# A change to a kernel

A Trainium2 kernel in Tile. Each change is traced through the code before it is run; then its result is given, and at the end why.

## The inputs

From the reference program:

~~~python
D_MODEL = 1024
BATCH = 1
SEQ = 1024
DEPTH = 1
D_INNER = 2 * D_MODEL
D_ATTN = D_INNER // 2
D_SSM = D_INNER - D_ATTN
SB_HEAD_DIM = 64
SB_HEADS = D_ATTN // SB_HEAD_DIM
SSM_HEAD_DIM = 64
SSM_HEADS = D_SSM // SSM_HEAD_DIM
SSM_GROUPS = 2
SSM_STATE = 128
CONV_WIDTH = 4
SSD_CHUNK = 128
Q_BLOCK = 128
NORM_EPS = 1e-6
D_XBC = D_SSM + 2 * SSM_GROUPS * SSM_STATE
D_PROJ = 4 * D_ATTN + D_XBC + SSM_HEADS + D_SSM
DT_MIN = 1e-3
DT_MAX = 1e-1
kernel_name = "hybrid_stickbreak_ssd_layer"
_drawn_inputs = setup_inputs
def setup_inputs(seed: int = 0) -> dict:
    key = jax.random.key(seed)
    ks = jax.random.split(key, 16)
    f = jnp.float32
    nrm = jax.random.normal
    x = nrm(ks[0], (BATCH, SEQ, D_MODEL), f)
    c = nrm(ks[1], (BATCH, D_MODEL), f)
    w_ada = nrm(ks[2], (DEPTH, D_MODEL, 3 * D_MODEL), f) * D_MODEL ** -0.5
    b_ada = 0.02 * nrm(ks[3], (DEPTH, 3 * D_MODEL), f)
    norm_in_gain = 1.0 + 0.1 * nrm(ks[4], (DEPTH, D_MODEL), f)
    w_in = nrm(ks[5], (DEPTH, D_MODEL, D_PROJ), f) * D_MODEL ** -0.5
    conv_w = nrm(ks[6], (DEPTH, CONV_WIDTH, D_XBC), f) * CONV_WIDTH ** -0.5
    conv_b = 0.02 * nrm(ks[7], (DEPTH, D_XBC), f)
    dt0 = jnp.exp(jax.random.uniform(ks[8], (DEPTH, SSM_HEADS), f, math.log(DT_MIN), math.log(DT_MAX)))
    dt_bias = dt0 + jnp.log(-jnp.expm1(-dt0))
    a_log = jnp.log(jax.random.uniform(ks[9], (DEPTH, SSM_HEADS), f, 1.0, 16.0))
    d_skip = 1.0 + 0.1 * nrm(ks[10], (DEPTH, SSM_HEADS), f)
    sb_norm_gain = 1.0 + 0.1 * nrm(ks[11], (DEPTH, D_ATTN), f)
    ssm_norm_gain = 1.0 + 0.1 * nrm(ks[12], (DEPTH, D_SSM), f)
    w_out = nrm(ks[13], (DEPTH, D_INNER, D_MODEL), f) * D_INNER ** -0.5
    norm_f_gain = 1.0 + 0.1 * nrm(ks[14], (D_MODEL,), f)
    return {"x": x, "c": c, "w_ada": w_ada, "b_ada": b_ada, "norm_in_gain": norm_in_gain,
            "w_in": w_in, "conv_w": conv_w, "conv_b": conv_b, "dt_bias": dt_bias,
            "a_log": a_log, "d_skip": d_skip, "sb_norm_gain": sb_norm_gain,
            "ssm_norm_gain": ssm_norm_gain, "w_out": w_out, "norm_f_gain": norm_f_gain}
def setup_inputs(seed=0):
    import zlib
    import numpy as np
    out = dict(_drawn_inputs(seed))
    spreads = {}
    factors = {'conv_b': 7.982, 'd_skip': 4.35}
    for name, (base, spread) in spreads.items():
        noise = np.random.default_rng([zlib.crc32(name.encode()), seed]).standard_normal(out[name].shape)
        drawn = base * np.exp(spread * noise) if base else spread * noise
        out[name] = jnp.asarray(drawn.astype(out[name].dtype))
    for name, factor in factors.items():
        out[name] = (out[name] * factor).astype(out[name].dtype)
    return out
~~~

## The kernel

This version passes the check below. Parts that the changes do not touch are left out, as marked.

~~~python
from contextlib import ExitStack
import concourse.bass as bass
import concourse.tile as tile
from concourse import mybir
from concourse.masks import make_identity
from concourse._compat import with_exitstack
F32 = mybir.dt.float32
F32R = mybir.dt.float32r
AF = mybir.ActivationFunctionType
ALU = mybir.AluOpType
AX = mybir.AxisListType
P = 128
S = 1024
D = 1024
KT = 8
TB = 8
HALF = 512
DP = 6672
EPS = 1e-6
C_Q, C_K, C_V, C_Z, C_XBC, C_DT, C_ZS = 0, 1024, 2048, 3072, 4096, 5632, 5648
@with_exitstack
def hybrid_layer_kernel(
    ctx: ExitStack,
    tc: tile.TileContext,
    x: bass.AP,
    c: bass.AP,
    w_ada: bass.AP,
    b_ada: bass.AP,
    norm_in_gain: bass.AP,
    w_in: bass.AP,
    conv_w: bass.AP,
    conv_b: bass.AP,
    dt_bias: bass.AP,
    a_log: bass.AP,
    d_skip: bass.AP,
    sb_norm_gain: bass.AP,
    ssm_norm_gain: bass.AP,
    w_out: bass.AP,
    norm_f_gain: bass.AP,
# ... lines 40 to 49 stand in the diff
    sp = ctx.enter_context(tc.tile_pool(name="sp", bufs=2))
    dr = ctx.enter_context(tc.tile_pool(name="dr", bufs=1, space=bass.MemoryType.DRAM))
    pj = ctx.enter_context(tc.tile_pool(name="pj", bufs=2, space=bass.MemoryType.PSUM))
    pz = ctx.enter_context(tc.tile_pool(name="pz", bufs=4, space=bass.MemoryType.PSUM))
    pt = ctx.enter_context(tc.tile_pool(name="pt", bufs=1, space=bass.MemoryType.PSUM))
    pv = ctx.enter_context(tc.tile_pool(name="pv", bufs=1, space=bass.MemoryType.PSUM))
    uid = [0]
    def mk(pool, tag, shape, dtype=F32, bufs=None):
        uid[0] += 1
        kw = {} if bufs is None else {"bufs": bufs}
        return pool.tile(shape, dtype, tag=tag, name=f"{tag}_{uid[0]}", **kw)
    def const(name, shape, dtype=F32):
        return cp.tile(shape, dtype, tag=name, name=name)
    def big(dtype=F32):
        return mk(sp, "big", [P, S], dtype, bufs=8)
    def duo(dtype=F32):
        return mk(sp, "be", [P, 2, S], dtype, bufs=4)
    def bank(pool, tag):
        return mk(pool, tag, [P, HALF])
    rows = mk(sp, "cbm", [P, 2, P], bufs=2)[:, 0, :]
    SP.dma_start(rows[0:8, :], c.rearrange("o (k p) -> (o k) p", p=P))
    SP.dma_start(rows[8:24, :], b_ada[:, 0:2048].rearrange("o (k p) -> (o k) p", p=P))
    SP.dma_start(rows[24:32, :], norm_in_gain.rearrange("o (k p) -> (o k) p", p=P))
    ident = const("ident", [P, P])
    make_identity(nc, ident)
    ones = const("ones", [P, P])
# ... lines 76 to 81 left out
    cols = const("cols", [P, P])
    V.tensor_copy(cols[:, 0:32], pr[:, :32])
    cact = const("cact", [P, 8])
# ... lines 85 to 89 left out
        G.affine_select(out=tri, in_=ones, compare_op=ALU.is_ge, fill=0.0, base=0,
                        pattern=[[1, P]], channel_multiplier=-1)
        tmp4 = mk(sp, "st", [P, 4, P], bufs=2)
        trigt = tmp4[:, 0, :]
        G.affine_select(out=trigt, in_=ones, compare_op=ALU.is_gt, fill=0.0, base=0,
                        pattern=[[-1, P]], channel_multiplier=1)
# ... lines 96 to 123 left out
    def run(gen):
        for _ in gen:
            pass
    def chain(*gens):
        for g_ in gens:
            yield from g_
    def weave(*parts, until_first=False):
        live = [[g_, tot, 0.0] for g_, tot in parts]
        head = live[0]
        while live if not until_first else head in live:
            it = min(live, key=lambda z: z[2] / z[1])
            try:
                it[2] += next(it[0])
            except StopIteration:
                live.remove(it)
    h_hi, h_lo = [None] * KT, [None] * KT
    def wtile(dtype, tag):
        return mk(wp, tag, [P, 544], dtype, bufs={"raw": 2, "whi": 4, "wlo": 4}[tag])
    def split(raw, n, lo_eng=None):
        hi, lo = wtile(F32R, "whi")[:, :n], wtile(F32R, "wlo")[:, :n]
        if pinned[0]:
            V.tensor_copy(hi, raw[:, :n])
        else:
# ... lines 147 to 164 stand in the diff
        for n, (w, h) in enumerate(((whi, h_hi[k]), (whi, h_lo[k]), (wlo, h_hi[k]))):
# ... lines 166 to 193 stand in the diff
            for k in range(KT):
                whi, wlo, ws = wts[k]
# ... lines 196 to 201 stand in the diff
                A.copy(v_tiles[j][:, i * P:(i + 1) * P], ps[:, j * P:(j + 1) * P])
            if with_dt:
                V.tensor_tensor(dt_raw[:, i, :], ps[:, 256:272], dtb, op=ALU.add)
            yield 1.4
    def v_alloc():
        return [mk(sp, "v", [P, S], bufs=3) for _ in range(2)]
    xt = [None] * TB
    ssq = const("ssq", [P, TB])
    rstd = const("rstd", [P, TB])
    shc = const("shc", [P, 8])
    gsc = const("gsc", [P, 8])
    ind = const("ind", [P, 1])
    V.tensor_reduce(ind, ident.rearrange("p (q r) -> p q r", r=32)[:, :, 0], axis=AX.X, op=ALU.add)
    cact32 = mk(sp, "st", [P, KT, 32], bufs=2)
    V.tensor_copy(cact32, cact.unsqueeze(2).broadcast_to([P, KT, 32]))
    def load_x(i):
        xt[i] = big()
        SP.dma_start(xt[i], x[0, i * P:(i + 1) * P, :])
    def load_ada(k):
        pair = []
        for s in range(2):
# ... lines 223 to 243 left out
    for col, tag in ((10, "raw"), (8, "wlo")):
# ... lines 245 to 274 left out
    def modulate(k, hb):
        if hb == 0:
            h_hi[k] = hp.tile([P, S], F32R, tag=f"hh{k}", name=f"hh{k}")
            h_lo[k] = hp.tile([P, S], F32R, tag=f"hl{k}", name=f"hl{k}")
        ptt = bank(pt, "pt") if n_mod[0] % 2 else bank(pz, "pz")
# ... lines 280 to 282 left out
        sl = slice(hb * HALF, (hb + 1) * HALF)
        n_mod[0] += 1
        hf = hfs[:, n_mod[0] // 2 % 2, n_mod[0] % 2 * HALF:(n_mod[0] % 2 + 1) * HALF]
        A.activation(hf, ptt, AF.Identity, scale=gsc[:, k:k + 1], bias=shc[:, k:k + 1])
        V.tensor_copy(h_hi[k][:, sl], hf)
        (G if hb else V).tensor_tensor(h_lo[k][:, sl], hf, h_hi[k][:, sl].bitcast(F32), op=ALU.subtract)
    def mm_h(k, hb):
        ws = slice(k * P, (k + 1) * P)
        sl = slice(hb * HALF, (hb + 1) * HALF)
# ... lines 292 to 302 left out
    for n in range(2):
        whi, wlo = mk(sp, "sq", [P, S], F32R, bufs=2), wlos[:, n]
        for g, raw in enumerate(first[n]):
# ... lines 306 to 352 left out
        th = mk(sp, "th", [P, S], bufs=1)
        A.activation(th, dst, AF.Tanh)
        V.scalar_tensor_tensor(dst, th, 1.0, dst, op0=ALU.add, op1=ALU.mult)
    def conv_tile(j, dst):
        box = []
        def evac(b, ps):
# ... lines 359 to 363 left out
    u_d = dr.tile([KT, P, S], F32, tag="u_d", name="u_d")
    y_d = dr.tile([KT, P, S], F32, tag="y_d", name="y_d")
    sq_s = mk(sp, "sq", [P, S], bufs=2)
    xs = [None] * 8
# ... lines 368 to 370 left out
    for j, ps, dst in ((10, ps_c, Cg[0]), (8, ps_b, Bg[0])):
# ... lines 372 to 379 left out
    def xs_tiles(js):
        for j in js:
            xs[j] = big()
            yield from conv_tile(j, xs[j])
    def bc_tiles(g):
        Cg[g] = mk(sp, "bc", [P, S], bufs=4)
        yield from conv_tile(10 + g, Cg[g])
        Bg[g] = mk(sp, "bc", [P, S], bufs=4)
        yield from conv_tile(8 + g, Bg[g])
# ... lines 389 to 395 left out
    V.tensor_tensor(ex, ex, den, op=ALU.mult)
    usq = den
    V.tensor_tensor(usq, ex, ex, op=ALU.mult)
# ... lines 399 to 402 left out
        V.tensor_tensor(ser, ser, usq, op=ALU.mult)
        V.tensor_scalar_add(ser, ser, 1.0 / (2 * n + 1))
    V.tensor_tensor(ser, ser, ex, op=ALU.mult)
    dt_t = const("dt_t", [P, TB, 16])
    dt_tf = dt_t.rearrange("p i h -> p (i h)")
    V.tensor_scalar(dt_tf, dt_f, 0.0, None, op0=ALU.max)
    V.scalar_tensor_tensor(dt_tf, ser, 2.0, dt_tf, op0=ALU.mult, op1=ALU.add)
    ld = tmp3[:, 1, :].rearrange("p (i h) -> p i h", h=16)
    ldf = ld.rearrange("p i h -> p (i h)")
    V.tensor_tensor(ld, dt_t, aneg.unsqueeze(1).broadcast_to([P, TB, 16]), op=ALU.mult)
# ... lines 413 to 424 left out
    def ssd_group(g):
# ... lines 426 to 428 left out
        for ch in range(TB):
# ... lines 430 to 471 left out
            if ch < TB - 1:
                G.tensor_tensor(xd[:, 1], xd[:, 0],
                                dte[:, ch, hs].unsqueeze(2).broadcast_to([P, 8, 64]), op=ALU.mult)
                pst = bank(pv, "pv")
                K(T.matmul(pst, cbm[:, 1, :], xd[:, 1].rearrange("p h r -> p (h r)"), start=True, stop=True))
                nst = mk(sp, "st", [P, 8, 64], bufs=2)
                psv = pst.rearrange("p (h r) -> p h r", r=64)
                if ch == 0:
                    V.tensor_copy(nst, psv)
                else:
                    V.tensor_tensor(nst, st, cd.unsqueeze(2).broadcast_to([P, 8, 64]), op=ALU.mult)
                    V.tensor_tensor(nst, nst, psv, op=ALU.add)
                st = nst
            yield 3.4
    def gate_ssm(j):
        box = []
        def evac(b, ps):
            if b == 0:
                box.append(mk(sp, "th", [P, S], bufs=1))
            th, sl = box[0], slice(b * HALF, (b + 1) * HALF)
            A.activation(th[:, sl], ps, AF.Tanh, scale=0.5)
            V.scalar_tensor_tensor(th[:, sl], th[:, sl], 1.0, ps, op0=ALU.add, op1=ALU.mult)
            V.tensor_tensor(xs[j][:, sl], xs[j][:, sl], th[:, sl], op=ALU.mult)
        yield from inproj_f(C_ZS + j * P, evac)
# ... lines 496 to 506 stand in the diff
            K(T.matmul(pr_[:, i:i + 1], sq[:, i * P:(i + 1) * P], ones[:, 0:1], start=True, stop=True))
        r = const(name, [P, TB])
# ... lines 509 to 521 stand in the diff
            if b == 0:
                parts.extend((big(F32R), big(F32R)))
            hi, lo = parts[-2:]
            sl = slice(b * HALF, (b + 1) * HALF)
            A.copy(hi[:, sl], ps)
            V.tensor_tensor(lo[:, sl], ps, hi[:, sl].bitcast(F32), op=ALU.subtract)
        for base in (C_Q, C_K):
            yield from inproj_f(base + p * P, evac)
        box[p] = parts
    zgs = {}
    def zgate_evac(p):
        def evac(b, ps):
# ... lines 534 to 542 stand in the diff
    GROUPS = {7: ((7, 0, 512), (7, 512, 512)), 6: ((6, 0, 512), (6, 512, 384)),
              5: ((5, 0, 384), (5, 384, 384)), 4: ((4, 0, 384), (4, 384, 256)),
              3: ((3, 0, 512), (2, 0, 384)), 1: ((1, 0, 256), (0, 0, 128))}
# ... lines 546 to 733 stand in the diff
        vs[p], vs[p + 1] = tl
        yield from inproj_v(p // 2, False, tl, None)
# ... lines 736 to 808 stand in the diff
            for k in range(KT):
                yh, yl = yt[k // 4]
# ... lines 811 to 819 stand in the diff
            if n == 0:
                V.tensor_tensor(r[:, sl], r[:, sl], gf_b[:, sl], op=ALU.mult)
            if n == 1:
                V.tensor_tensor(part[:, 0:1], part[:, 0:1], part[:, 1:2], op=ALU.add)
        V.tensor_tensor(fi, part[:, 0:1], part[:, 2:3], op=ALU.add)
        A.activation(fi, fi, AF.Sqrt, scale=1.0 / D, bias=eps_t[:, 0:1])
        V.reciprocal(fi, fi)
        A.activation(r[:, :HALF], r[:, :HALF], AF.Copy, scale=fi)
        V.scalar_tensor_tensor(r[:, HALF:], r[:, HALF:], fi, gf_b[:, HALF:], op0=ALU.mult, op1=ALU.mult)
        for b in range(2):
            sl = slice(b * HALF, (b + 1) * HALF)
            SP.dma_start(out[0, i * P:(i + 1) * P, sl], r[:, sl])
_INS = ["x", "c", "w_ada", "b_ada", "norm_in_gain", "w_in", "conv_w", "conv_b", "dt_bias", "a_log",
        "d_skip", "sb_norm_gain", "ssm_norm_gain", "w_out", "norm_f_gain"]
_OUTS = [((1, S, D), "float32")]
def kernel(**inputs):
    import numpy as _np
    import concourse.bacc as _bacc
    import concourse.tile as _tile
    from concourse import mybir as _mybir
    from concourse.bass_utils import run_bass_kernel_spmd as _run
    nc = _bacc.Bacc("TRN2", target_bir_lowering=False, num_devices=1)
    arrays, args = {}, []
    for name in _INS:
        a = _np.ascontiguousarray(inputs[name])
        arrays[f"in_{name}_dram"] = a
        args.append(nc.dram_tensor(f"in_{name}_dram", a.shape, _mybir.dt.from_np(a.dtype), kind="ExternalInput").ap())
    for i, (shape, dtype) in enumerate(_OUTS):
        dt = _mybir.dt.from_np(_np.dtype(dtype))
        args.append(nc.dram_tensor(f"out_{i}_dram", shape, dt, kind="ExternalOutput").ap())
# ... lines 850 to 852 left out
    got = tuple(r.results[0][f"out_{i}_dram"] for i in range(len(_OUTS)))
    return got[0]
~~~

## The check

Each version is built for the chip and then run in the instruction-level simulator with its race detector on. The run must end, and the outputs must be finite and agree with the reference within bounds. A version can fail by a data race, a semaphore race, a deadlock, NaN or inf, wrong values, a read of memory that it has not written, or a refusal by the build. The simulator fills memory that was never written with NaN and refuses most reads of bytes that still belong to an earlier tile. Tile gives a tile its slot at its first write; tiles of one tag take their slots in the order in which the code first writes them, while other ready work may be reordered; a deadlock over slots is found when the kernel is built. The race detector takes semaphore waits and drains, with what follows from them, as order. Queue order serves between TensorE's matmuls and transposes, except in the row-tile case below; on another engine it does not order a compute instruction's write after an earlier compute instruction's read, whatever the distance. It also counts as data races, when nothing orders them, two engines on one PSUM bank and 32-partition quadrant, reads included; two matmuls from different row tiles of one tiling mode into one bank and quadrant; and two Pool instructions in which different Q7 cores both read or both write the same 16 partitions, the cores being counted from each operand's start partition. A wait on an engine's compute instruction covers its earlier compute instructions. Most reads of SBUF or PSUM bytes last written under another tensor's name are refused, padding included.

## Change 1, to the kernel above

~~~diff
--- before.py
+++ after.py
@@ -40,10 +40,17 @@
     out: bass.AP,
 ):
     nc = tc.nc
-    V, A, G, T, SP = nc.vector, nc.scalar, nc.gpsimd, nc.tensor, nc.sync
     pinned = [False]
     def K(ins):
         return tc.keep_in_program_order(ins) if pinned[0] else ins
+    class Engine:
+        def __init__(self, eng):
+            self.eng = eng
+        def __getattr__(self, name):
+            op = getattr(self.eng, name)
+            return lambda *args, **kw: K(op(*args, **kw))
+    V, A, G, SP = Engine(nc.vector), Engine(nc.scalar), Engine(nc.gpsimd), Engine(nc.sync)
+    T = nc.tensor
     cp = ctx.enter_context(tc.tile_pool(name="cp", bufs=1))
     hp = ctx.enter_context(tc.tile_pool(name="hp", bufs=1))
     wp = ctx.enter_context(tc.tile_pool(name="wp", bufs=2))
@@ -147,18 +154,68 @@
             A.copy(hi, raw[:, :n])
         (lo_eng or G).tensor_tensor(lo, raw[:, :n], hi.bitcast(F32), op=ALU.subtract)
         return hi, lo
-    last_w = [None]
     def load_f(col, tag="raw"):
-        halves = []
-        for g in range(2):
-            raw = wtile(F32, tag)[:, :HALF]
-            last_w[0] = SP.dma_start(raw.rearrange("p (k f) -> p k f", f=P),
-                                     w_in[0][g * HALF:(g + 1) * HALF, col:col + P]
-                                     .rearrange("(k p) f -> p k f", p=P))
-            halves.append(raw)
-        return halves
+        return [load_piece(("f", col, g), tag) for g in range(2)]
     def split_f(halves):
         return [split(raw, HALF) for raw in halves]
+    pieces, ready, raws = [], [], []
+    at = {"split": 0, "wide": 0, "done": 0}
+    row = {}
+    def load_piece(piece, tag="raw"):
+        kind, a, g = piece[0], piece[1], piece[2]
+        raw = wtile(F32, tag)
+        if kind == "f":
+            src = w_in[0][g * HALF:(g + 1) * HALF, a:a + P].rearrange("(k p) f -> p k f", p=P)
+            SP.dma_start(raw[:, :HALF].rearrange("p (k f) -> p k f", f=P), src)
+        elif kind == "v":
+            src = w_in[0][2 * g * P:2 * (g + 1) * P, C_V + a * 256:C_V + (a + 1) * 256]
+            SP.dma_start(raw[:, :HALF].rearrange("p (k f) -> p k f", f=256),
+                         src.rearrange("(k p) f -> p k f", p=P))
+        elif kind == "g":
+            SP.dma_start(raw[:, :HALF], w_ada[0][a * P:(a + 1) * P, 2048 + g * HALF:2048 + (g + 1) * HALF])
+        elif kind == "b":
+            SP.dma_start(raw[0:1, :HALF], b_ada[:, 2048 + g * HALF:2048 + (g + 1) * HALF])
+        else:
+            src = piece[3][4 * g:4 * g + 4, :, a * P:(a + 1) * P]
+            SP.dma_start(raw[:, :HALF].rearrange("p (k t) -> p k t", t=P), src.rearrange("k p t -> p k t"))
+        return raw[:, :HALF]
+    def ahead():
+        n = at["split"]
+        while len(raws) < min(len(pieces), n + 2):
+            raws.append(load_piece(pieces[len(raws)]))
+        if n == len(pieces):
+            return False
+        kind, a, g = pieces[n][0], pieces[n][1], pieces[n][2]
+        raw = raws[n]
+        if kind in "gb":
+            sl = slice(g * HALF, (g + 1) * HALF)
+            if kind == "b":
+                gate = row["sum"][0:1, sl]
+                V.tensor_tensor(gate, gate, raw[0:1, :], op=ALU.add)
+            elif a == 0:
+                if g == 0:
+                    row["sum"] = mk(sp, "sq", [P, S], bufs=2)
+                V.tensor_scalar_mul(row["sum"][:, sl], raw, cact[:, 0:1])
+            else:
+                V.scalar_tensor_tensor(row["sum"][:, sl], raw, cact[:, a:a + 1], row["sum"][:, sl],
+                                       op0=ALU.mult, op1=ALU.add)
+        else:
+            if at["wide"] - at["done"] == 4:
+                return False
+            ready.append(split(raw, HALF))
+            at["wide"] += 1
+        at["split"] += 1
+        while len(raws) < min(len(pieces), n + 3):
+            raws.append(load_piece(pieces[len(raws)]))
+        return True
+    def take(n):
+        while len(ready) < n:
+            assert ahead()
+        got = ready[:n]
+        del ready[:n]
+        return got
+    def used(n=1):
+        at["done"] += n
     def mm_f(ps, wts, k, b):
         ws = slice(k % 4 * P, (k % 4 + 1) * P)
         whi, wlo = wts[k // 4]
@@ -166,28 +223,36 @@
             K(T.matmul(ps, w[:, ws], h[:, b * HALF:(b + 1) * HALF],
                        start=(k == 0 and n == 0), stop=(k == KT - 1 and n == 2)))
     def inproj_f(col, evac):
-        wts = split_f(load_f(col))
+        wts = take(2) if pinned[0] else split_f(load_f(col))
         for b in range(2):
             ps = bank(pj, "pj")
             for k in range(KT):
                 mm_f(ps, wts, k, b)
+                if pinned[0]:
+                    ahead()
+                    if b and k % 4 == 3:
+                        used()
                 yield 0.7
             evac(b, ps)
     def inproj_v(vc, with_dt, v_tiles, dt_raw):
         n = 272 if with_dt else 256
         wts = {}
-        for k0 in range(0, KT, 2):
-            raw = wtile(F32, "raw")
-            rv = raw[:, :2 * n].rearrange("p (k f) -> p k f", f=n)
-            rs = slice(k0 * P, (k0 + 2) * P)
-            SP.dma_start(rv[:, :, :256], w_in[0][rs, C_V + vc * 256:C_V + (vc + 1) * 256]
-                         .rearrange("(k p) f -> p k f", p=P))
-            if with_dt:
+        if not with_dt:
+            for q, (whi, wlo) in enumerate(take(4)):
+                for k in range(2):
+                    wts[2 * q + k] = (whi, wlo, slice(k * n, (k + 1) * n))
+        else:
+            for k0 in range(0, KT, 2):
+                raw = wtile(F32, "raw")
+                rv = raw[:, :2 * n].rearrange("p (k f) -> p k f", f=n)
+                rs = slice(k0 * P, (k0 + 2) * P)
+                SP.dma_start(rv[:, :, :256], w_in[0][rs, C_V + vc * 256:C_V + (vc + 1) * 256]
+                             .rearrange("(k p) f -> p k f", p=P))
                 SP.dma_start(rv[:, :, 256:272], w_in[0][rs, C_DT:C_DT + 16]
                              .rearrange("(k p) f -> p k f", p=P))
-            whi, wlo = split(raw, 2 * n)
-            for k in range(2):
-                wts[k0 + k] = (whi, wlo, slice(k * n, (k + 1) * n))
+                whi, wlo = split(raw, 2 * n)
+                for k in range(2):
+                    wts[k0 + k] = (whi, wlo, slice(k * n, (k + 1) * n))
         for i in range(TB):
             ps = bank(pj, "pj")
             ts_ = slice(i * P, (i + 1) * P)
@@ -196,6 +261,10 @@
                 K(T.matmul(ps[:, :n], h_hi[k][:, ts_], whi[:, ws], start=(k == 0), stop=False))
                 K(T.matmul(ps[:, :n], h_hi[k][:, ts_], wlo[:, ws], start=False, stop=False))
                 K(T.matmul(ps[:, :n], h_lo[k][:, ts_], whi[:, ws], start=False, stop=(k == KT - 1)))
+                if not with_dt:
+                    if i == TB - 1 and k % 2:
+                        used()
+                    ahead()
                 if k == 3:
                     yield 1.4
             for j in range(2):
@@ -496,11 +565,14 @@
         if j == 0:
             A.activation(sq_s, xs[j], AF.Square)
         else:
-            sq = mk(sp, "om", [P, 1028], bufs=2)
-            A.activation(sq[:, :S], xs[j], AF.Square)
-            G.tensor_tensor(sq_s, sq_s, sq[:, :S], op=ALU.add)
+            sq = mk(sp, "th", [P, S], bufs=1) if pinned[0] else mk(sp, "om", [P, 1028], bufs=2)[:, :S]
+            A.activation(sq, xs[j], AF.Square)
+            G.tensor_tensor(sq_s, sq_s, sq, op=ALU.add)
         G.tensor_tensor(xs[j], xs[j], cols[:, 100 + j:101 + j].broadcast_to([P, S]), op=ALU.mult)
-        SP.dma_start(u_d[j], xs[j])
+        if pinned[0]:
+            after(8.0, lambda: SP.dma_start(u_d[j], xs[j]))
+        else:
+            SP.dma_start(u_d[j], xs[j])
     def row_rstd(sq, eps_i, name):
         pr_ = bank(pt, "pt")
         for i in range(TB):
@@ -509,13 +581,30 @@
         A.activation(r, pr_[:, 0:TB], AF.Sqrt, scale=1.0 / D, bias=eps_t[:, eps_i:eps_i + 1])
         V.reciprocal(r, r)
         return r
+    clock = [0.0]
+    events, late = [], {"A": [], "V": []}
+    credit = {"A": 0.0, "V": 0.0}
+    RATE = {"A": 1.1, "V": 0.8}
+    def after(delay, fn):
+        events.append((clock[0] + delay, fn))
+    def pop(q):
+        _, fn = late[q].pop(0)
+        fn()
+    def tick(us):
+        clock[0] += us
+        for q in "AV":
+            credit[q] = credit[q] + us * RATE[q] if late[q] else 0.0
+            while late[q] and credit[q] >= 0.0:
+                credit[q] -= late[q][0][0]
+                pop(q)
+        for ev in sorted((e for e in events if e[0] <= clock[0]), key=lambda e: e[0]):
+            events.remove(ev)
+            ev[1]()
+    def flush(q, upto):
+        while not upto():
+            pop(q)
+            credit[q] = min(credit[q], 0.0)
     sq_a_box = []
-    def chunks(w):
-        if w <= 512:
-            return [(0, max(w, 256))]
-        if w == 640:
-            return [(0, 384), (384, 256)]
-        return [(0, 512), (512, w - 512)] if w != 768 else [(0, 512), (512, 256)]
     def qk(p, box):
         parts = []
         def evac(b, ps):
@@ -534,9 +623,8 @@
             if b == 0:
                 zgs[p] = mk(sp, "bc", [P, S], bufs=4)
             zg = zgs[p][:, b * HALF:(b + 1) * HALF]
-            A.activation(zg, ps, AF.Tanh, scale=0.5)
-            V.scalar_tensor_tensor(zg, zg, 1.0, ps, op0=ALU.add, op1=ALU.mult)
-            V.tensor_scalar(zg, zg, cols[:, 92 + p:93 + p], 0.5, op0=ALU.mult, op1=ALU.mult)
+            A.activation(zg, ps, AF.Sigmoid)
+            V.scalar_tensor_tensor(zg, zg, cols[:, 92 + p:93 + p], ps, op0=ALU.mult, op1=ALU.mult)
         return evac
     def zgate(p):
         yield from inproj_f(C_Z + p * P, zgate_evac(p))
@@ -546,188 +634,193 @@
     ROUND = (("v", 2, -1), ("s", 7, 0), ("t", 1, -1), ("t", 0, -1), ("s", 6, 0), ("v", 0, -1), ("s", 5, 0),
              ("t", 7, 0), ("s", 4, 0), ("t", 6, 0), ("v", 6, 0), ("s", 3, 0), ("t", 5, 0), ("t", 4, 0),
              ("v", 4, 0), ("s", 1, 0), ("t", 3, 0), ("t", 2, 0))
-    def attn_all(box, vs, need):
-        tiles, pav = {}, {}
-        def scores(p, g):
-            need(p)
-            qh, ql, kh, kl = box[p]
-            for i in {i for i, _, _ in GROUPS[g]}:
-                if i % 2 == 1:
-                    tiles[p, i // 2] = [duo(), duo()]
-            oms = [mk(sp, "om", [P, 1028], bufs=2), mk(sp, "bc", [P, S], bufs=4)]
-            parts = []
-            for i, c0, cw_ in GROUPS[g]:
-                zs = [bank(pz, "pz") for _ in range(2)]
-                mw = max(cw_, 256)
-                for n, (a, k_) in enumerate(((qh, kh), (qh, kl), (ql, kh))):
-                    for e in range(2):
-                        r = slice(64 * e, 64 * e + 64)
-                        K(T.matmul(zs[e][:, :mw], a[r, i * P:(i + 1) * P], k_[r, c0:c0 + mw],
-                                   start=(n == 0), stop=(n == 2)))
-                parts.append((i, c0, cw_, zs))
-            at = {}
+    tiles, pav = {}, {}
+    seq = {"made": 0, "scanned": [], "weights": set()}
+    def scores(p, g):
+        qh, ql, kh, kl = box[p]
+        flush("A", lambda: not late["A"])
+        n_ = seq["made"]
+        flush("V", lambda: len(seq["scanned"]) >= n_ - 1)
+        seq["made"] += 1
+        for i in {i for i, _, _ in GROUPS[g]}:
+            if i % 2 == 1:
+                tiles[p, i // 2] = [duo(), duo()]
+        oms = [mk(sp, "om", [P, 1028], bufs=2), mk(sp, "bc", [P, S], bufs=4)]
+        parts = []
+        for i, c0, cw_ in GROUPS[g]:
+            zs = [bank(pz, "pz") for _ in range(2)]
+            mw = max(cw_, 256)
+            for n, (a, k_) in enumerate(((qh, kh), (qh, kl), (ql, kh))):
+                for e in range(2):
+                    r = slice(64 * e, 64 * e + 64)
+                    K(T.matmul(zs[e][:, :mw], a[r, i * P:(i + 1) * P], k_[r, c0:c0 + mw],
+                               start=(n == 0), stop=(n == 2)))
+            parts.append((i, c0, cw_, zs))
+        off = {}
+        for i, _, _, _ in parts:
+            off.setdefault(i, 0 if i == g else 512)
+        def sigmoids(i, c0, cw_, z, e):
+            W = (i + 1) * P
+            last = c0 + cw_ == W
+            be, om = tiles[p, i // 2][e][:, i % 2], oms[e][:, off[i] + c0:off[i] + c0 + cw_]
+            A.activation(om, z[:, :cw_], AF.Sigmoid, scale=-0.125)
+            A.activation(be[:, c0:c0 + cw_ - last], z[:, :cw_ - last], AF.Sigmoid, scale=0.125)
+            if last:
+                late["V"].append((0.75 + 1.9e-3 * (W - P), lambda: scan(i, e)))
+                late["V"].append((0.25 + 0.95e-3 * W, lambda: weights(i, e)))
+        def scan(i, e):
+            W = (i + 1) * P
+            om = oms[e][:, off[i]:off[i] + W]
+            diag, rest = om[:, W - P:W][:, ::-1], om[:, 0:W - P][:, ::-1]
+            V.tensor_tensor_scan(diag, diag, ident[:, ::-1], 0.0, op0=ALU.mult, op1=ALU.max)
+            if i:
+                V.tensor_tensor_scan(rest, rest, rest, om[:, W - P:W - P + 1],
+                                     op0=ALU.mult, op1=ALU.bypass)
+        def weights(i, e):
+            W = (i + 1) * P
+            be, om = tiles[p, i // 2][e][:, i % 2], oms[e][:, off[i]:off[i] + W]
+            V.memset(be[:, W - 1:W], 0.0)
+            V.tensor_tensor(be[:, :W - 1], be[:, :W - 1], om[:, 1:W], op=ALU.mult)
+            seq["weights"].add((p, i, e))
+            if e == 1 and i == parts[-1][0]:
+                seq["scanned"].append((p, g))
+        for e in range(2):
             for i, c0, cw_, zs in parts:
-                W = (i + 1) * P
-                at.setdefault(i, 0 if i == g else 512)
-                last = c0 + cw_ == W
-                for e in range(2):
-                    be, om = tiles[p, i // 2][e][:, i % 2], oms[e][:, at[i] + c0:at[i] + c0 + cw_]
-                    if c0 == 0:
-                        V.memset(be[:, W - 1:W], 0.0)
-                    A.activation(om, zs[e][:, :cw_], AF.Sigmoid, scale=-0.125)
-                    A.activation(be[:, c0:c0 + cw_ - last], zs[e][:, :cw_ - last], AF.Sigmoid, scale=0.125)
-            for i in at:
-                W = (i + 1) * P
-                for e in range(2):
-                    be, om = tiles[p, i // 2][e][:, i % 2], oms[e][:, at[i]:at[i] + W]
-                    diag, rest = om[:, W - P:W][:, ::-1], om[:, 0:W - P][:, ::-1]
-                    V.tensor_tensor_scan(diag, diag, ident[:, ::-1], 0.0, op0=ALU.mult, op1=ALU.max)
-                    if i:
-                        V.tensor_tensor_scan(rest, rest, rest, om[:, W - P:W - P + 1],
-                                             op0=ALU.mult, op1=ALU.bypass)
-                    V.tensor_tensor(be[:, :W - 1], be[:, :W - 1], om[:, 1:W], op=ALU.mult)
-            yield 2.0
-        def turned(p, i):
+                cost = 0.3 + 1.6e-3 * cw_
+                late["A"].append((cost, lambda i=i, c0=c0, cw_=cw_, z=zs[e], e=e: sigmoids(i, c0, cw_, z, e)))
+        tick(1.8)
+    bare = [False]
+    def turned(p, i):
+        for e in range(2):
+            if (p, i, e) not in seq["weights"]:
+                flush("A", lambda: (p, i, e) in seq["weights"] or not late["A"])
+                flush("V", lambda: (p, i, e) in seq["weights"])
+            be = tiles[p, i // 2][e][:, i % 2]
+            for j0 in range(0, i + 1, 4):
+                j1 = min(i + 1, j0 + 4)
+                ptt = bank(pj, "pj") if bare[0] and (e + j0 // 4) % 2 else bank(pt, "pt")
+                for j in range(j0, j1):
+                    K(T.transpose(ptt[:, (j - j0) * P:(j - j0 + 1) * P], be[:, j * P:(j + 1) * P], ident))
+                A.copy(be[:, j0 * P:j1 * P], ptt[:, :(j1 - j0) * P])
+                tick(0.11 * (j1 - j0))
+                fill(0.5 + 0.1 * (j1 - j0))
+    def values(p, i0):
+        tl, hb, q0 = tiles.pop((p, i0 // 2)), i0 // 4, i0 % 4
+        if q0 == 2:
+            pav[p] = bank(pv, "pv")
+        for j in range(i0 + 2):
+            u = int(j > i0)
             for e in range(2):
-                be = tiles[p, i // 2][e][:, i % 2]
-                for j0 in range(0, i + 1, 4):
-                    j1 = min(i + 1, j0 + 4)
-                    ptt = bank(pt, "pt")
-                    for j in range(j0, j1):
-                        K(T.transpose(ptt[:, (j - j0) * P:(j - j0 + 1) * P], be[:, j * P:(j + 1) * P], ident))
-                    A.copy(be[:, j0 * P:j1 * P], ptt[:, :(j1 - j0) * P])
-                    yield 1.0 + 0.2 * (j1 - j0)
-        def values(p, i0):
-            tl, hb, q0 = tiles.pop((p, i0 // 2)), i0 // 4, i0 % 4
-            if q0 == 2:
-                pav[p] = bank(pv, "pv")
-            for j in range(i0 + 2):
-                u = int(j > i0)
-                for e in range(2):
-                    K(T.matmul(pav[p][64 * e:64 * e + 64, (q0 + u) * P:(q0 + 2) * P],
-                             vs[p][:, j * P + 64 * e:j * P + 64 * e + 64],
-                             tl[e][:, u:2, j * P:(j + 1) * P], start=(j == 0), stop=(j > i0)))
-            if q0 == 2:
-                return
-            sl = slice(hb * HALF, (hb + 1) * HALF)
-            if p == 0 and hb == 1:
-                sq_a_box.append(mk(sp, "sq", [P, S], bufs=2))
-            sq_a = sq_a_box[0]
-            if p == 0:
-                A.activation(sq_a[:, sl], pav[p], AF.Square)
-            else:
-                sq = mk(sp, "th", [P, S], bufs=1)
-                A.activation(sq[:, sl], pav[p], AF.Square)
-                G.tensor_tensor(sq_a[:, sl], sq_a[:, sl], sq[:, sl], op=ALU.add)
-            V.tensor_tensor(zgs[p][:, sl], pav[p], zgs[p][:, sl], op=ALU.mult)
-            if hb == 0:
-                SP.dma_start(y_d[p], zgs[p])
-        for p in range(9):
-            for what, i, before in ROUND:
-                if not 0 <= p + before < 8:
-                    continue
-                if what == "v":
-                    values(p + before, i)
-                else:
-                    yield from (scores if what == "s" else turned)(p + before, i)
-    row = {}
-    def gate_sum(k0, k1):
-        if k0 == 0:
-            row["sum"] = mk(sp, "sq", [P, S], bufs=2)
-        gate_b = row["sum"]
-        for k in range(k0, k1):
-            for g in range(2):
-                gw = wtile(F32, "raw")[:, :HALF]
-                sl = slice(g * HALF, (g + 1) * HALF)
-                SP.dma_start(gw, w_ada[0][k * P:(k + 1) * P, 2048 + g * HALF:2048 + (g + 1) * HALF])
-                if k == 0:
-                    V.tensor_scalar_mul(gate_b[:, sl], gw, cact[:, 0:1])
-                else:
-                    V.scalar_tensor_tensor(gate_b[:, sl], gw, cact[:, k:k + 1], gate_b[:, sl],
-                                           op0=ALU.mult, op1=ALU.add)
-            yield 0.05
+                K(T.matmul(pav[p][64 * e:64 * e + 64, (q0 + u) * P:(q0 + 2) * P],
+                           vs[p][:, j * P + 64 * e:j * P + 64 * e + 64],
+                           tl[e][:, u:2, j * P:(j + 1) * P], start=(j == 0), stop=(j > i0)))
+        if q0 == 2:
+            return
+        sl = slice(hb * HALF, (hb + 1) * HALF)
+        if p == 0 and hb == 1:
+            sq_a_box.append(mk(sp, "sq", [P, S], bufs=2))
+        sq_a = sq_a_box[0]
+        if p == 0:
+            A.activation(sq_a[:, sl], pav[p], AF.Square)
+        else:
+            sq = mk(sp, "th", [P, S], bufs=1)
+            A.activation(sq[:, sl], pav[p], AF.Square)
+            G.tensor_tensor(sq_a[:, sl], sq_a[:, sl], sq[:, sl], op=ALU.add)
+        V.tensor_tensor(zgs[p][:, sl], pav[p], zgs[p][:, sl], op=ALU.mult)
+        if hb == 0:
+            after(5.0, lambda: SP.dma_start(y_d[p], zgs[p]))
+        tick(0.2 * i0 + 0.4)
     def gate_row():
-        gate_b = row["sum"]
+        gate = row["sum"]
         for b in range(2):
             sl = slice(b * HALF, (b + 1) * HALF)
-            gw = wtile(F32, "raw")[:, :HALF]
-            SP.dma_start(gw[0:1, :], b_ada[:, 2048 + b * HALF:2048 + (b + 1) * HALF])
-            V.tensor_tensor(gate_b[0:1, sl], gate_b[0:1, sl], gw[0:1, :], op=ALU.add)
             pg = bank(pj, "pj")
-            K(T.matmul(pg, ones, gate_b[:, sl], start=True, stop=True))
-            V.tensor_copy(gate_b[:, sl], pg)
-        yield 1.7
-        row["gate"] = gate_b
-    def load_wout(base, hi_t, lo_t, k, tag):
-        for g in range(2):
-            raw = wtile(F32, tag)[:, :HALF]
-            sl = slice(g * HALF, (g + 1) * HALF)
-            with tc.issue_after(last_w[0].ins):
-                SP.dma_start(raw, w_out[0][base + k * P:base + (k + 1) * P, sl])
-            G.tensor_copy(hi_t[k][:, sl], raw)
-            V.tensor_tensor(lo_t[k][:, sl], raw, hi_t[k][:, sl].bitcast(F32), op=ALU.subtract)
-    WT = ("raw", "whi", "wlo") * 3
-    AT = ("raw",) * 8
-    def slot(tag):
-        return mk(sp, tag, [P, S], bufs={"big": 8, "v": 3, "bc": 4}[tag])
-    def load_y(src, i, tag, mark):
-        yr = slot(tag)
-        V.tensor_copy(yr[:, 0:1], mark)
-        SP.dma_start(yr.rearrange("p (k t) -> p k t", t=P), src[:, :, i * P:(i + 1) * P].rearrange("k p t -> p k t"))
-        return [split(yr[:, g * HALF:(g + 1) * HALF], HALF, V) for g in range(2)]
-    def outproj(yt, w_h, w_l, evac):
+            K(T.matmul(pg, ones, gate[:, sl], start=True, stop=True))
+            A.copy(gate[:, sl], pg)
+            yield 2.1
+    def outproj(w_h, w_l, evac):
+        yt = take(2)
         for b in range(2):
             ps = bank(pj, "pj")
             sl = slice(b * HALF, (b + 1) * HALF)
             for k in range(KT):
+                if w_l is wo_l and not w_l[k]:
+                    need_k[0](k)
                 yh, yl = yt[k // 4]
                 ks = slice(k % 4 * P, (k % 4 + 1) * P)
                 for n, (y, w) in enumerate(((yh, w_h[k]), (yh, w_l[k]), (yl, w_h[k]))):
                     K(T.matmul(ps, y[:, ks], w[:, sl], start=(k == 0 and n == 0), stop=(k == KT - 1 and n == 2)))
+                if b and k % 4 == 3:
+                    used()
+                ahead()
                 yield 0.7
             evac(sl, ps)
     t2_d = dr.tile([TB, P, D], F32, tag="t2_d", name="t2_d")
-    marks = {n: const(f"mark{n}", [P, 1]) for n in (0, 4, 6)}
-    YT = ("v",) + ("big",) * 5 + ("bc",) * 2
-    XT = ("big",) * 3 + ("bc",) * 5
+    need_k = []
     wo_h, wo_l = [None] * KT, [None] * KT
+    wa_h, wa_l = [None] * KT, [None] * KT
     def turn():
-        wts = split_f(load_f(C_Z + 7 * P))
-        V.tensor_copy(marks[0], wts[1][0][:, 0:1].bitcast(F32))
+        wts = take(2)
+        pss = [bank(pj, "pj") for _ in range(2)]
         for b in range(2):
-            ps = bank(pj, "pj")
             for k in range(KT):
-                mm_f(ps, wts, k, b)
+                whi = wts[k // 4][0]
+                K(T.matmul(pss[b], whi[:, k % 4 * P:(k % 4 + 1) * P], h_lo[k][:, b * HALF:(b + 1) * HALF],
+                           start=(k == 0), stop=False))
+                if k % 2:
+                    ahead()
+                if k % 4 == 3:
+                    yield 0.93
+        raw_w = [None] * KT
+        for b in range(2):
+            for k in range(KT):
+                w2 = wts[k // 4]
+                ws = slice(k % 4 * P, (k % 4 + 1) * P)
+                for n in range(2):
+                    K(T.matmul(pss[b], w2[n][:, ws], h_hi[k][:, b * HALF:(b + 1) * HALF],
+                               start=False, stop=(k == KT - 1 and n == 1)))
                 if b:
                     wo_h[k] = hp.tile([P, S], F32R, tag=f"hh{k}", name=f"woh{k}")
-                    wo_l[k] = hp.tile([P, S], F32R, tag=f"hl{k}", name=f"wol{k}")
-                    load_wout(1024, wo_h, wo_l, k, WT[k])
-                yield 0.7
-            zgate_evac(7)(b, ps)
+                    if k % 4 == 3:
+                        used()
+                else:
+                    raw_w[k] = hp.tile([P, S], F32, tag=f"hl{k}", name=f"wor{k}")
+                    SP.dma_start(raw_w[k], w_out[0][1024 + k * P:1024 + (k + 1) * P, :])
+                ahead()
+                yield 0.47
+            zgate_evac(7)(b, pss[b])
+        def split_k(k):
+            if wo_l[k]:
+                return
+            wo_l[k] = (hp.tile([P, S], F32R, tag=f"hl{k - 1}", name=f"wol{k}") if k else
+                       mk(sp, "v", [P, S], F32R, bufs=3))
+            split_wout(raw_w[k], wo_h[k], wo_l[k])
+        for k in range(KT):
+            after(1.0 * k, lambda k=k: split_k(k))
+        need_k.append(split_k)
+    def split_wout(raw, hi, lo):
+        for g in range(2):
+            sl = slice(g * HALF, (g + 1) * HALF)
+            G.tensor_copy(hi[:, sl], raw[:, sl])
+            V.tensor_tensor(lo[:, sl], raw[:, sl], hi[:, sl].bitcast(F32), op=ALU.subtract)
     def out_ssm():
+        x_at = {}
+        def load_x2(i):
+            x_at[i] = mk(sp, "big", [P, S], bufs=8) if i < 3 else mk(sp, "bc", [P, S], bufs=4)
+            SP.dma_start(x_at[i], x[0, i * P:(i + 1) * P, :])
+        load_x2(0)
         for i in range(TB):
-            with tc.issue_after(last_w[0].ins):
-                yt = load_y(u_d, i, YT[i], marks[0])
-            t3 = slot("v") if i < 7 else mk(sp, "th", [P, S], bufs=1)
+            t3 = mk(sp, "v", [P, S], bufs=3)
             def evac(sl, ps):
-                V.scalar_tensor_tensor(t3[:, sl], ps, rstds["s"][:, i:i + 1], row["gate"][:, sl],
+                V.scalar_tensor_tensor(t3[:, sl], ps, rstds["s"][:, i:i + 1], row["sum"][:, sl],
                                        op0=ALU.mult, op1=ALU.mult)
-            yield from outproj(yt, wo_h, wo_l, evac)
-            t2 = slot(XT[i])
-            V.tensor_copy(t2[:, 0:1], marks[0])
-            with tc.issue_after(last_w[0].ins):
-                SP.dma_start(t2, x[0, i * P:(i + 1) * P, :])
-            if i in (4, 6):
-                V.tensor_copy(marks[i], t3[:, 0:1])
-                row[i] = True
+            yield from outproj(wo_h, wo_l, evac)
+            t2 = x_at.pop(i)
             G.tensor_tensor(t2, t2, t3, op=ALU.add)
-            SP.dma_start(t2_d[i], t2)
-    T6 = 28.0
-    TT = 40.0
-    weave((ssd_group(0), 27.0), (chain(bc_tiles(1), xs_tiles(range(4, 8))), 62.0))
+            after(6.0, lambda t2=t2, i=i: SP.dma_start(t2_d[i], t2))
+            if i + 1 < TB:
+                load_x2(i + 1)
     box, vs = {}, {0: v_cur[0], 1: v_cur[1]}
-    weave((ssd_group(1), 27.0), (chain(*[gate_ssm(j) for j in range(4)], qk(0, box)), 63.0))
-    pinned[0] = True
     rstds = {}
     def v_next(p):
         tl = v_alloc()
@@ -736,73 +829,152 @@
     def rows_s():
         rstds["s"] = row_rstd(sq_s, 1, "r_s")
         yield 0.9
-    sides = [(chain(zgate(0), *[gate_ssm(j) for j in range(4, 8)], qk(1, box)), 78.4),
-             (chain(zgate(1), qk(2, box), rows_s(), v_next(2)), 56.9),
-             (chain(zgate(2), gate_sum(0, 4), qk(3, box), gate_sum(4, 8), zgate(3)), 45.2),
-             (chain(qk(4, box), v_next(4)), 44.8),
-             (chain(zgate(4), gate_row(), qk(5, box), zgate(5)), 46.5),
-             (chain(qk(6, box), v_next(6)), 44.8),
-             (chain(zgate(6), qk(7, box), turn()), 44.8),
-             (out_ssm(), TT)]
+    SIDES = (("z0", "g4", "g5", "g6", "g7", "q1"), ("z1", "q2", "r", "v2"), ("z2", "q3", "z3"), ("q4", "v4"),
+             ("z4", "q5", "z5"), ("q6", "G", "v6"), ("z6", "q7", "t7"), ("o",))
+    COST = {"z": 11.2, "g": 11.2, "q": 22.4, "r": 0.9, "v": 22.4, "t": 11.3, "G": 4.2, "o": 56.0}
+    gates = [("g", k, g) for k in range(KT) for g in range(2)] + [("b", 0, 0), ("b", 0, 1)]
+    gens, totals = [], []
+    for p, side in enumerate(SIDES):
+        todo = []
+        for job in side:
+            what, n = job[0], int(job[1:] or 0)
+            todo.append({"z": lambda n=n: zgate(n), "g": lambda n=n: gate_ssm(n), "q": lambda n=n: qk(n, box),
+                         "r": rows_s, "v": lambda n=n: v_next(n), "t": turn, "G": gate_row,
+                         "o": out_ssm}[what])
+            starts = {"z": [C_Z + n * P], "t": [C_Z + n * P], "g": [C_ZS + n * P],
+                      "q": [C_Q + n * P, C_K + n * P]}.get(what, [])
+            for col in starts:
+                pieces += [("f", col, g) for g in range(2)]
+                if 2 <= p <= 4:
+                    pieces += gates[:2]
+                    del gates[:2]
+            if what == "v":
+                pieces += [("v", n // 2, g) for g in range(4)]
+        if p == 4:
+            pieces += gates
+        gens.append(todo)
+        totals.append(sum(COST[job[0]] for job in side))
+    pieces += [("y", i, g, u_d) for i in range(TB) for g in range(2)]
+    pieces += [("y", i, g, y_d) for i in range(TB) for g in range(2)]
+    weave((ssd_group(0), 27.0), (chain(bc_tiles(1), xs_tiles(range(4, 8))), 62.0))
+    weave((ssd_group(1), 27.0), (chain(*[gate_ssm(j) for j in range(4)], qk(0, box)), 63.0))
+    ahead(), ahead()
+    pinned[0] = True
     def side_all():
-        for p, (gen, tot) in enumerate(sides):
-            for cost in gen:
-                yield p, cost / tot
+        for p, todo in enumerate(gens):
+            for job in todo:
+                for cost in job():
+                    yield p, cost / totals[p], cost
     side = side_all()
-    done = [0.0]
+    done, upto = [0.0], [0.1]
     def side_step():
-        p, share = next(side)
+        p, share, cost = next(side)
         done[0] = max(done[0], p) + share
-    def need(p):
-        while p not in box:
+        tick(cost)
+    def count(what, i):
+        if what == "s":
+            return 4.0
+        if what == "v":
+            return 0.0
+        return 2 * sum(0.5 + 0.1 * (min(i + 1, j0 + 4) - j0) for j0 in range(0, i + 1, 4))
+    PER_PAIR = sum(count(what, i) for what, i, _ in ROUND)
+    raw_a = [None] * KT
+    def load_a(k, raw):
+        raw_a[k] = raw
+        SP.dma_start(raw, w_out[0][k * P:(k + 1) * P, :])
+    def split_a(k, lo):
+        wa_l[k] = lo()
+        split_wout(raw_a[k], wa_h[k], wa_l[k])
+    def front():
+        for k in range(4):
+            load_a(k, big())
+        for k in range(4):
+            wa_h[k] = big(F32R)
+            after(6.0 + 2.0 * k, lambda k=k: split_a(k, lambda: big(F32R) if k else mk(sp, "bc", [P, S], F32R, bufs=4)))
+    def back(k):
+        raw, hi = duo(), duo(F32R)
+        wa_h[k], wa_h[k + 1] = hi[:, 0], hi[:, 1]
+        lo = []
+        def place(n):
+            if k == 4:
+                return mk(sp, "bc", [P, S], F32R, bufs=4) if n else big(F32R)
+            if not lo:
+                lo.append(duo(F32R))
+            return lo[0][:, n]
+        for n in range(2):
+            after(2.0, lambda n=n: load_a(k + n, raw[:, n]))
+            after(8.0 + 2.0 * n, lambda n=n: split_a(k + n, lambda: place(n)))
+    def fill(share):
+        upto[0] += share / PER_PAIR
+        while done[0] < (min(upto[0], 7.0 - 1e-6) if bare[0] else upto[0]):
             side_step()
-    PER_PAIR = 6 * 2.0 + 24 * 1.0 + 72 * 0.2
-    LEAD = 0.1
-    upto = LEAD
-    for share in attn_all(box, vs, need):
-        upto += share / PER_PAIR
-        while done[0] < upto:
-            side_step()
-    tail = side
-    while 6 not in row:
-        next(tail)
+    for p in range(9):
+        for what, i, before in ROUND:
+            if not 0 <= p + before < 8:
+                continue
+            if what == "v":
+                values(p + before, i)
+            elif what == "t":
+                turned(p + before, i)
+            else:
+                while p not in box:
+                    side_step()
+                scores(p, i)
+                if (p, i) == (7, 7):
+                    bare[0] = False
+                    upto[0] = 7.0
+                fill(4.0)
+            if (p, what, i) == (6, "s", 1):
+                while done[0] < 7.0 - 1e-6:
+                    side_step()
+                bare[0] = True
+            if (p, what, i) == (7, "s", 1):
+                front()
+            if p == 8 and what == "v":
+                back(4 if i else 6)
+    def more(us):
+        left = us
+        for _, _, cost in side:
+            tick(cost)
+            left -= cost
+            if left <= 0:
+                return
+    more(8.0)
     r_a = row_rstd(sq_a_box[0], 0, "r_a")
     gf_b = mk(sp, "v", [P, S], bufs=3)
-    V.tensor_copy(gf_b[:, 0:1], r_a[:, 0:1])
-    SP.dma_start(gf_b, norm_f_gain.unsqueeze(0).broadcast_to([P, D]))
-    wa = [mk(sp, "big", [P, S], F32R, bufs=8) for _ in range(8)]
-    for w_ in wa:
-        V.tensor_copy(w_[:, 1:2], marks[4])
-    for n in range(4):
-        w_ = duo(F32R)
-        wa += [w_[:, 0], w_[:, 1]]
-        V.tensor_copy(w_[:, :, 0:1], r_a[:, 0:2].unsqueeze(2))
-    wa_h, wa_l = wa[0::2], wa[1::2]
-    for k in range(KT):
-        load_wout(0, wa_h, wa_l, k, AT[k])
-    run(tail)
+    after(4.0, lambda: SP.dma_start(gf_b, norm_f_gain.unsqueeze(0).broadcast_to([P, D])))
+    more(1e9)
     fs = const("fs", [P, TB])
+    def load_t2(i):
+        t2 = mk(sp, "om", [P, 1028], bufs=2)[:, :S]
+        SP.dma_start(t2, t2_d[i])
+        return t2
+    def run_ticking(gen):
+        for cost in gen:
+            tick(cost)
+    t2s = {0: load_t2(0)}
     for i in range(TB):
-        yt = load_y(y_d, i, "bc", marks[6])
-        t2 = mk(sp, "om", [P, 1028], bufs=2)[:, :S]
-        V.tensor_copy(t2[:, 0:1], r_a[:, i:i + 1])
-        SP.dma_start(t2, t2_d[i])
+        t2 = t2s[i]
         r = mk(sp, "v", [P, S], bufs=3)
         sq = mk(sp, "th", [P, S], bufs=1)
         fi = fs[:, i:i + 1]
         if i < TB - 1:
+            t2s[i + 1] = load_t2(i + 1)
             def evac(sl, ps):
-                V.scalar_tensor_tensor(r[:, sl], ps, r_a[:, i:i + 1], row["gate"][:, sl],
+                V.scalar_tensor_tensor(r[:, sl], ps, r_a[:, i:i + 1], row["sum"][:, sl],
                                        op0=ALU.mult, op1=ALU.mult)
-            run(outproj(yt, wa_h, wa_l, evac))
-            V.tensor_tensor(r, r, t2, op=ALU.add)
+                V.tensor_tensor(r[:, sl], r[:, sl], t2[:, sl], op=ALU.add)
+            run_ticking(outproj(wa_h, wa_l, evac))
+            def finish(r=r, sq=sq, fi=fi, i=i):
+                V.reciprocal(fi, fi)
+                V.scalar_tensor_tensor(r, r, fi, gf_b, op0=ALU.mult, op1=ALU.mult)
+                after(3.0, lambda: SP.dma_start(out[0, i * P:(i + 1) * P, :], r))
             A.activation(sq, r, AF.Square, accum_out=fi)
             A.activation(fi, fi, AF.Sqrt, scale=1.0 / D, bias=eps_t[:, 0:1])
-            V.reciprocal(fi, fi)
-            V.scalar_tensor_tensor(r, r, fi, gf_b, op0=ALU.mult, op1=ALU.mult)
-            SP.dma_start(out[0, i * P:(i + 1) * P, :], r)
+            after(3.0, finish)
             continue
         part = const("part", [P, 3])
+        yt = take(2)
         cuts = ((0, 512), (512, 768), (768, 1024))
         for n, (c0, c1) in enumerate(cuts):
             ps = bank(pj, "pj")
@@ -811,9 +983,10 @@
                 ks = slice(k % 4 * P, (k % 4 + 1) * P)
                 for m, (y, w) in enumerate(((yh, wa_h[k]), (yh, wa_l[k]), (yl, wa_h[k]))):
                     K(T.matmul(ps[:, :c1 - c0], y[:, ks], w[:, c0:c1],
-                             start=(k == 0 and m == 0), stop=(k == KT - 1 and m == 2)))
+                               start=(k == 0 and m == 0), stop=(k == KT - 1 and m == 2)))
+                tick(0.7)
             sl = slice(c0, c1)
-            V.scalar_tensor_tensor(r[:, sl], ps[:, :c1 - c0], r_a[:, i:i + 1], row["gate"][:, sl],
+            V.scalar_tensor_tensor(r[:, sl], ps[:, :c1 - c0], r_a[:, i:i + 1], row["sum"][:, sl],
                                    op0=ALU.mult, op1=ALU.mult)
             V.tensor_tensor(r[:, sl], r[:, sl], t2[:, sl], op=ALU.add)
             A.activation(sq[:, sl], r[:, sl], AF.Square, accum_out=part[:, n:n + 1])
~~~

### Trace

Step 1. The hunks in order.
- Engines: V, A, G and SP become `Engine` wrappers, so every op passes through `K` and is kept in program order once `pinned[0]` is set.
- Weight pieces: `load_piece`, `ahead`, `take`, `used`; tags raw (2), whi (4), wlo (4), and sq for `row["sum"]`.
- `inproj_f`, `inproj_v`: take split pieces when pinned; banks pj (2).
- `gate_ssm`: square goes to "th"; the `u_d` store is delayed by `after`.
- `clock`, `events`, `late`, `tick`, `flush`: a host-side order of emission.
- `zgate_evac`: Sigmoid instead of Tanh.
- `scores`, `turned`, `values`: delayed sigmoids, scans and weights; transposes may use pj while `bare`.
- `gate_row`, `outproj`, `turn`, `out_ssm`: `wo_l` moves to hl(k-1), with `wo_l[0]` in tag "v" (3 bufs); t3 in "v"; x in big or bc.
- Side schedule: SIDES, COST, `fill`, `front`, `back`.
- The tail: t2 preloads, `finish`, the last tile in three cuts.

Step 2. Does raw, with two buffers, hold? After the split of piece n, `at["split"]` is n+1 and `raws` is filled to n+3, so pieces n+1 and n+2 are outstanding. Piece n's raw was read by its split before the load of n+2 is emitted. Two slots suffice at the first, middle and last trips.

Step 3. Can `assert ahead()` fail in `take`? At a `take`, the previous job has called `used` for each of its pieces: two in `inproj_f` (b=1, k=3 and 7), four in `inproj_v` (k=1, 3, 5, 7 of i=7), two in `turn`. So wide - done equals len(ready), which is below n. Piece order follows SIDES. The 18 gate pieces go 8 in side 2, 4 in side 3 and 6 in side 4, and both "b" pieces precede z5, hence `gate_row`. The assertion holds.

Step 4. Tag sq: `sq_a` takes the free slot in round 0 at `values(0, 4)`. `row["sum"]` needs the slot of `sq_s`, last read in `rows_s` (side 1, before v2). Gate pieces lie behind v2's four and z2's two, and only four may be wide, so they come after `rows_s`. No cycle there.

Step 5. Are `y_d` reads emitted before the last store? `after(5.0, ...)` delays `y_d[7]`. PER_PAIR is 6*4.0 = 24 for scores plus 19.2 for turns (3.6+3.4+3.2+3.0+1.8+1.6+1.4+1.2), that is 43.2. At `values(7, 0)`, upto is 7 + (43.2+2.6)/43.2 = 8.060. With 0.7/56 = 0.0125 a step, 85 steps of `out_ssm` are out. The store follows near step 93. The piece of `y_d` with k 4..7 is piece 17, loaded once piece 15 is split, which needs the second `used` of i=5, near step 96. The margin is about three steps, but the order is right.

Step 6. Tag "v", three slots. `v_next(6)` makes `vs[6]` and `vs[7]` in side 5, starting at 26.6/49 = 0.54 of it. `values(4, 0)` comes at upto about 5.285, so `vs[4]` is dead by then. The slots hold `vs[5]`, `vs[6]`, `vs[7]`, and `vs[5]` dies at `values(5, 0)` in round 6. Earlier generations fit likewise.

Step 7. Who takes the third slot? `split_k(0)` does: `mk(sp, "v", [P, S], F32R, bufs=3)` for `wo_l[0]`. Every `outproj(wo_h, wo_l, evac)` reads it as `w_l[0]`, so it stays live through all eight tiles of `out_ssm`. It is first written when? Side 6 really yields 11.2 + 22.4 + 3.72 + 7.52 = 44.84 against 44.9, so `while done[0] < 7.0 - 1e-6` after (6, "s", 1) also takes the first step of `out_ssm`. There `need_k[0](0)` writes `wo_l[0]`. From here the slots are `vs[6]`, `vs[7]`, `wo_l[0]`, all live.

Step 8. When does t3 of i=0 want a slot? `t3 = mk(sp, "v", ...)` gets it at its first write, in `evac` after b=0, k=7. In round 7 the order is v2(6), s7(7), t1(6), t0(6), s6(7), v0(6).
- At s7: upto = 7.0 + 4/43.2 = 7.0926. Steps run to done = 7.1, which is 8 steps; the eighth yields at k=7 of b=0.
- At t1(6), e=0: `fill(0.7)` gives 7.1088. Step 9 resumes the generator, runs `evac(sl, ps)` and so writes t3.
- `values(6, 0)`, which reads `vs[6][:, j * P + 64 * e: ...]`, is emitted only after s6.

So the first write of t3 precedes, in emission order, the last read of `vs[6]`, and no slot of "v" is free.

Step 9. Could the scheduler still reach `values(6, 0)` while t3 waits? V is pinned, so V stops at t3. TensorE is pinned by `K` as well. Between t3's evac and `values(6, 0)` the fills go on: t1 e=1 to 7.125, t0 to 7.1528, s6 to 7.2454, hence 20 steps. Step 17 opens i=1, b=0 with `ps = bank(pj, "pj")`. The pj pool has two banks: ps of i=0, b=0 waits for the blocked evac, and ps of i=0, b=1 waits for the evac behind it. So the matmul of step 17 has no bank, and the `values(6, 0)` matmuls stand behind it in TensorE order.

The ring: t3's write needs the slot of `vs[6]`; that needs `values(6, 0)`; that needs the i=1 matmul ahead of it; that needs a pj bank; that needs t3's write. Neither `vs[7]` (pair 7) nor `wo_l[0]` can be released sooner.

Step 10. Did the earlier code have the same ring? There V was not pinned, and the third "v" slot went to `yr`, freed by its two splits before t3; no weight lived in "v". The new long tenant is `wo_l[0]`.

Step 11. Other places, briefly. hl(k-1) for `wo_l[k]` follows the split that reads `raw_w[k-1]`, since splits run in ascending k. `raw_w[k]` is loaded after all `h_lo` reads, which `turn` does first. `be`'s last column is cleared in `weights` before the product is turned. `t2_d` stores fire 6 units after each tile, well before their reloads. The builder's handling of a pinned instruction whose slot is absent is not printed, but the ring needs only the stated order.

Step 12. Weighing. The pieces, the gate sum and the `y_d` order close. The "v" ring does not depend on run-time timing: emission order is fixed by host arithmetic and both engines are pinned. It should be found as a slot deadlock when the kernel is built, ahead of any race or value. The forecast is a deadlock.

Verdict before the run: it deadlocks (chance of passing: 6 in 100).

### Result

The version deadlocked.

~~~text
DeadlockException: Deadlock detected!
Tile raw_1285_8538 (needed by I-8539, InstDMACopy from kernel.py::51) is waiting for a slot of tag 'raw' of pool 'wp' (bufs=2); all of that tag's slots are held by raw_1258_8349, raw_1261_8370.
Tile v_1263_8376 (needed by I-8511, InstTensorScalarPtr from kernel.py::51) is waiting for a slot of tag 'v' of pool 'sp' (bufs=3); all of that tag's slots are held by v_1097_7254, v_1098_7255, v_1265_8378.
Tile pj_1298_8596 (needed by I-8597, InstMatmult from kernel.py::752) is waiting for a slot of tag 'pj' of pool 'pj' (bufs=2); all of that tag's slots are held by pj_1264_8377, pj_1280_8512.
If the tiles on a line above must be live at the same time, raise bufs= for their tag or give some of them another tag.
  line 1023, in kernel: with _tile.TileContext(nc, schedule_with_timeline_sim=True) as tc:
~~~

## Trying a fix

Steps 7 to 9 found this ring. In the message `v_1263_8376` is `t3` of `i=0`; `v_1097_7254` and `v_1098_7255` are `vs[6]` and `vs[7]`, and `v_1265_8378` is `wo_l[0]`. The `pj` line is step 9's matmul, the `raw` line a load behind V. That one `t3` needs another slot.

~~~diff
--- before.py
+++ after.py
@@ -811,5 +811,5 @@
         load_x2(0)
         for i in range(TB):
-            t3 = mk(sp, "v", [P, S], bufs=3)
+            t3 = mk(sp, "v", [P, S], bufs=3) if i else mk(sp, "th", [P, S], bufs=1)
             def evac(sl, ps):
                 V.scalar_tensor_tensor(t3[:, sl], ps, rstds["s"][:, i:i + 1], row["sum"][:, sl],
~~~

The slot of "th" is free after `values(6, 4)`. `t3` of `i=0` is written at steps 9 and 17, and its `G.tensor_tensor` is emitted at step 17, before `values(6, 0)` wants "th" at step 20. `t3` of `i=1` is written at step 25, after the last read of `vs[6]`. No space is added. The main risk is a second ring over the four "bc" slots, shared by the x tiles, `oms[1]`, `zgs[7]` and `wa_l`; a count finds exactly four live at the tightest places. Chance of passing: 66 in 100.

The patched version passed the check.

The run confirms that moving only the first `t3` to "th" clears the build and the check; the patched version was not run on a chip. It cures the fault and keeps the whole change. It gives up the free use of "th" at one place: the Square of `values(6, 0)` must now wait for the `G.tensor_tensor` of `i=0`. The count of the "bc" slots was not tested alone; passing shows only that no ring closed there.

## Why change 1 failed

The rule comes from the stated slot rule and from pinned order: the last reader of a slot must not be held behind the slot's next writer, either on one engine or, as here, through an instruction ahead of the reader that waits for that writer. Before the change V was not pinned. `wo_l[0]` lived in `hl0`, and the "v" slot that it now holds went to `yr`, which its two splits freed before `t3` was written.

On a chip. The build stops while the instructions are being ordered, so no program exists and nothing reaches a chip.

The trace in hindsight. The forecast of a deadlock was right, and steps 7 to 9 decided it; their counts hold when recounted. Step 11 left open how the builder treats a pinned instruction without a slot, and the result settles that. Step 9 did not list the wait for "raw". The trace named no second fault, and the patched version showed none.

To carry over. When a change pins engines to program order and puts a long-lived tile into a small tag, list that tag's live tiles at each first write and check that the last read of the tile to be displaced is not held behind that write, by one engine's order or through a chain of waits.
